# A change to a kernel

A Trainium2 kernel in Tile for eight cores. Each change is traced through the code before it is run; then its result is given, and at the end why.

## The inputs

From the reference program:

~~~python
D_MODEL = 1024
BATCH = 1
SEQ = 2048
DEPTH = 1
HEAD_DIM = 64
RWKV_HEADS = 8
RWKV_WIDTH = RWKV_HEADS * HEAD_DIM
DECAY_LORA = 32
AAA_LORA = 32
ATTN_HEADS = 8
ATTN_WIDTH = ATTN_HEADS * HEAD_DIM
MIX_WIDTH = RWKV_WIDTH + ATTN_WIDTH
Q_RANK = 256
KV_RANK = 128
IDX_HEADS = 4
IDX_DIM = 64
TOPK_MAX = 256
Q_BLOCK = 128
NORM_EPS = 1e-6
LN_EPS = 1e-5
GN_EPS = 64e-5
SHIFT_SIZES = [RWKV_WIDTH, RWKV_WIDTH, RWKV_WIDTH, DECAY_LORA, AAA_LORA]
SHIFT_COLS = sum(SHIFT_SIZES)
IN_SIZES = [SHIFT_COLS, RWKV_WIDTH, Q_RANK, KV_RANK, IDX_DIM, IDX_HEADS, ATTN_WIDTH]
IN_COLS = sum(IN_SIZES)
SHIFT_SPLITS = np.cumsum(SHIFT_SIZES)[:-1].tolist()
IN_SPLITS = np.cumsum(IN_SIZES)[:-1].tolist()
kernel_name = "hymba_rwkv7_dsa_hybrid"
_drawn_inputs = setup_float32
def setup_float32(seed: int = 0) -> dict:
    key = jax.random.key(0)
    ks = jax.random.split(key, 24)
    L = DEPTH
    f32 = jnp.float32
    nrm = lambda k, shape, scale: scale * jax.random.normal(k, shape, f32)
    gain = lambda k, shape: 1.0 + 0.05 * jax.random.normal(k, shape, f32)
    hd = (L, RWKV_HEADS, HEAD_DIM)
    return {
        "x": nrm(ks[0], (BATCH, SEQ, D_MODEL), 1.0),
        "norm_g": gain(ks[1], (L, D_MODEL)),
        "w_in": nrm(ks[2], (L, D_MODEL, IN_COLS), D_MODEL ** -0.5),
        "mu_shift": jax.random.uniform(ks[3], (L, SHIFT_COLS), f32),
        "w0": jax.random.uniform(ks[4], (L, RWKV_WIDTH), f32, -2.0, 2.0),
        "w_up": nrm(ks[5], (L, DECAY_LORA, RWKV_WIDTH), 0.5 * DECAY_LORA ** -0.5),
        "a0": nrm(ks[6], (L, RWKV_WIDTH), 0.5),
        "a_up": nrm(ks[7], (L, AAA_LORA, RWKV_WIDTH), 0.5 * AAA_LORA ** -0.5),
        "k_k": 0.85 + 0.05 * jax.random.normal(ks[8], hd, f32),
        "k_a": gain(ks[9], hd),
        "r_k": nrm(ks[10], hd, 0.1),
        "gn_g": gain(ks[11], hd),
        "gn_b": nrm(ks[12], hd, 0.02),
        "q_norm_g": gain(ks[13], (L, Q_RANK)),
        "kv_norm_g": gain(ks[14], (L, KV_RANK)),
        "w_uq": nrm(ks[15], (L, Q_RANK, ATTN_WIDTH), Q_RANK ** -0.5),
        "w_uk": nrm(ks[16], (L, ATTN_HEADS, KV_RANK, HEAD_DIM), KV_RANK ** -0.5),
        "w_uv": nrm(ks[17], (L, ATTN_HEADS, KV_RANK, HEAD_DIM), KV_RANK ** -0.5),
        "w_qidx": nrm(ks[18], (L, Q_RANK, IDX_HEADS * IDX_DIM), Q_RANK ** -0.5),
        "kidx_g": gain(ks[19], (L, IDX_DIM)),
        "kidx_b": nrm(ks[20], (L, IDX_DIM), 0.02),
        "w_out": nrm(ks[21], (L, MIX_WIDTH, D_MODEL), MIX_WIDTH ** -0.5),
        "final_g": gain(ks[22], (D_MODEL,)),
    }
def setup_float32(seed=0):
    import zlib
    import numpy as np
    out = dict(_drawn_inputs(seed))
    spreads = {}
    factors = {'k_k': 200.0,
     'gn_g': 9.408,
     'gn_b': 24.479,
     'q_norm_g': 6.994,
     'kv_norm_g': 8.0,
     'kidx_g': 7.665,
     'kidx_b': 8.0,
     'w_up': 2.828,
     'k_a': 2.845,
     'r_k': 2.78}
    for name, (base, spread) in spreads.items():
        noise = np.random.default_rng([zlib.crc32(name.encode()), seed]).standard_normal(out[name].shape)
        drawn = base * np.exp(spread * noise) if base else spread * noise
        out[name] = __import__('jax').numpy.asarray(drawn.astype(out[name].dtype))
    for name, factor in factors.items():
        out[name] = (out[name] * factor).astype(out[name].dtype)
    return out
def setup_inputs():
    return {k: jnp.asarray(v).astype(jnp.bfloat16) for k, v in setup_float32(0).items()}
~~~

## The kernel

This version passes the check below. Parts that the changes do not touch are left out, as marked.

~~~python
import math
import concourse.bass as bass
from concourse import mybir
F32 = mybir.dt.float32
I32 = mybir.dt.int32
BF = mybir.dt.bfloat16
H = mybir.dt.float16
AF = mybir.ActivationFunctionType
OP = mybir.AluOpType
AX = mybir.AxisListType
ALL = ("core_a", "core_b", "hbm")
G8 = [list(range(8))]
NIT = 13
DBG = None
def input_shard_spec():
    return {
        "w_up": (None, None, ALL),
        "a_up": (None, None, ALL),
        "w0": (None, ALL),
        "a0": (None, ALL),
        "k_k": (None, ALL, None),
        "k_a": (None, ALL, None),
        "r_k": (None, ALL, None),
        "gn_g": (None, ALL, None),
        "gn_b": (None, ALL, None),
    }
def kernel(tc, ins, outs):
    nc = tc.nc
    V, S, P, G, Q = nc.vector, nc.scalar, nc.tensor, nc.gpsimd, nc.sync
    out = outs[0]
    def dbg(name, ap):
        if DBG is not None:
            t = nc.dram_tensor("dbg_" + name, list(ap.shape), ap.dtype)
            nc.sync.dma_start(out=t[tuple(slice(None) for _ in ap.shape)], in_=ap)
            DBG.append(name)
    def act(o, i, f, **kw):
        return S.activation(out=o, in_=i, func=f, **kw)
    def stt(o, a, s, b, o0, o1, eng=None, **kw):
        return (eng or V).scalar_tensor_tensor(out=o, in0=a, scalar=s, in1=b, op0=o0, op1=o1, **kw)
    def ts(o, a, s1, o0, s2=None, o1=None, eng=None, **kw):
        e = eng or V
        if o1 is None:
            return e.tensor_scalar(out=o, in0=a, scalar1=s1, scalar2=None, op0=o0, **kw)
        return e.tensor_scalar(out=o, in0=a, scalar1=s1, scalar2=s2, op0=o0, op1=o1, **kw)
    def tt(o, a, b, op, eng=None):
        return (eng or V).tensor_tensor(out=o, in0=a, in1=b, op=op)
    def opn(name, **kw):
        cm = tc.sbuf_pool(name=name, bufs=kw.pop("bufs", 1), reuse_waits="tile")
        return cm, cm.__enter__()
    def bcast(dst, src, repeat, pat="R p f -> S p R f", a2a=False):
        with tc.collective(replica_groups=G8, shared_outs=[dst[:]], sems=1) as cc:
            (sem,) = cc.sems
            nd = len(dst.shape) - 2
            names = " ".join("abcd"[:nd])
            d = dst[:].rearrange("p r %s -> p r (%s)" % (names, names)) if nd > 1 else dst[:]
            kw = {"rearrange": pat} if a2a else {"repeat": pat}
            inc = cc.remote_dma_broadcast_einops(d, src, remote_sem=sem, **kw)
            cc.wait_inc(sem, inc, acquire=[dst[:]])
    def a2a_rows(dst, src):
        with tc.collective(replica_groups=G8, shared_outs=[dst[:]], sems=1) as cc:
            (sem,) = cc.sems
            inc = 0
            for g_ in range(2):
                inc += cc.remote_dma_broadcast_einops(dst[:, :, g_, :], src[g_ * 64:(g_ + 1) * 64, :, :, :], remote_sem=sem,
                                                      rearrange="R f S h t -> S (h f) R t")
            cc.wait_inc(sem, inc, acquire=[dst[:]])
    with (
        tc.sbuf_pool(name="c", bufs=1) as C,
# ... lines 69 to 73 left out
    ):
        def dm(dt=F32):
            return PS.tile([128, 512 if dt == F32 else 1024], dt, tag="dm", name="dm")
        def rm(dt=F32):
            return PR.tile([128, 512 if dt == F32 else 1024], dt, tag="rm", name="rm")
        cmS, SP = opn("S")
# ... lines 80 to 84 left out
        xo = C.tile([128, 2, 1024], BF, name="xo")
        Q.dma_start(out=xo[:, 0, :], in_=x[bass.ds(pid * 128, 128), :])
        Q.dma_start(out=xo[:, 1, :], in_=x[bass.ds((pid + 4) % 8 * 128 + 1024, 128), :])
        def wload(lo, hi, name, tag=None):
            t = A.tile([128, 8, 512 if tag else hi - lo], BF, tag=tag or name, name=name)
            Q.dma_start(out=t[:, :, 0:hi - lo], in_=wink[:, :, lo:hi])
            return t
# ... lines 92 to 95 left out
        wuq = A.tile([128, 2, 512], BF, name="wuq")
        Q.dma_start(out=wuq[:], in_=ins["w_uq"][0].rearrange("(k p) c -> p k c", p=128))
        wuk = A.tile([128, 8, 64], BF, name="wuk")
        Q.dma_start(out=wuk[:], in_=ins["w_uk"][0].rearrange("h r d -> r h d"))
        idf = C.tile([128, 128], F32, name="idf")
        V.memset(idf[:], 0.0)
        G.affine_select(out=idf[:], in_=idf[:], compare_op=OP.not_equal, fill=1.0, base=0,
                        pattern=[[-1, 128]], channel_multiplier=1)
        grow = A.tile([128, 1024], BF, name="grow")
        G.dma_start(out=grow[:], in_=ins["norm_g"][0].partition_broadcast(128))
        idh = C.tile([128, 128], H, name="idh")
        V.tensor_copy(out=idh[:], in_=idf[:])
        idb = C.tile([128, 128], BF, name="idb")
        V.tensor_copy(out=idb[:], in_=idf[:])
        gq = A.tile([128, 256], F32, name="gq")
        G.dma_start(out=gq[:], in_=ins["q_norm_g"][0].partition_broadcast(128))
        gkv = A.tile([128, 256], F32, name="gkv")
        G.dma_start(out=gkv[:, 0:128], in_=ins["kv_norm_g"][0].partition_broadcast(128))
        G.dma_start(out=gkv[:, 128:192], in_=ins["kidx_g"][0].partition_broadcast(128))
        G.dma_start(out=gkv[:, 192:256], in_=ins["kidx_b"][0].partition_broadcast(128))
        wqi = A.tile([128, 2, 256], F32, name="wqi")
        G.dma_start(out=wqi[:], in_=ins["w_qidx"][0].rearrange("(k p) c -> p k c", p=128))
        mhalf = C.tile([128, 4], F32, name="mhalf")
        V.memset(mhalf[:], -0.5)
        rows = C.tile([32, 128], BF, name="rows")
        V.memset(rows[:], 0.0)
        wup = C.tile([128, 64], BF, name="wup")
        aup = C.tile([128, 64], BF, name="aup")
# ... lines 124 to 129 left out
        Q.dma_start(out=rows[3:4, :].rearrange("a (h c) -> a h c", h=2), in_=mu[:, 1536:1600].unsqueeze(1).broadcast_to([1, 2, 64]))
# ... lines 131 to 137 left out
        wuv = C.tile([128, 8, 64], BF, name="wuv")
        Q.dma_start(out=wuv[:], in_=ins["w_uv"][0].rearrange("h r d -> r h d"))
        def rsq(dst, src, n, div, eps):
            t = W2.tile([128, 4], F32, tag="rs", name="rs")
            ts(t[:, 0:n], src, 1.0 / div, OP.mult, eps, OP.add)
            tt(dst, t[:, 0:n], mhalf[:, 0:n], OP.pow, eng=G)
        ssq = C.tile([128, 2], F32, name="ssq")
        ro = C.tile([128, 2], F32, name="ro")
        xhT = A.tile([128, 8, 256], H, name="xhT")
        xlT = A.tile([128, 8, 256], H, name="xlT")
        for i in range(2):
            act(W2.tile([128, 1024], BF, tag="bl", name="junk")[:], xo[:, i, :], AF.Square, accum_out=ssq[:, i:i + 1])
            rsq(ro[:, i:i + 1], ssq[:, i:i + 1], 1, 1024.0, 1e-6)
        for i in range(2):
            xn = A.tile([128, 1024], F32, tag="xn", name="xn", bufs=2)
            xh = A.tile([128, 1024], H, tag="xh", name="xh", bufs=2)
            xl = A.tile([128, 1024], H, tag="xl", name="xl", bufs=2)
# ... lines 155 to 162 left out
        po = A.tile([128, 2, 452], F32, name="po")
# ... lines 164 to 170 left out
        ag = C.tile([128, 7, 128], H, name="ag")
# ... lines 172 to 177 left out
        sq4 = C.tile([128, 4], F32, name="sq4")
        rq4 = C.tile([128, 4], F32, name="rq4")
        bst = C.tile([128, 2, 6], F32, name="bst")
        bag = C.tile([128, 2, 2], F32, name="bag")
        rk2 = C.tile([128, 2], F32, name="rk2")
        for i in range(2):
            act(W2.tile([128, 1024], BF, tag="bl", name="junk")[:, 0:256], po[:, i, 0:256], AF.Square, accum_out=sq4[:, i:i + 1])
            act(W2.tile([128, 1024], BF, tag="bl", name="junk")[:, 0:128], po[:, i, 256:384], AF.Square, accum_out=sq4[:, 2 + i:3 + i])
# ... lines 186 to 190 left out
        cq = A.tile([128, 2, 256], F32, name="cq")
        kn = A.tile([128, 2, 64], F32, name="kn")
        k2 = A.tile([128, 2, 128], H, name="k2")
# ... lines 194 to 204 left out
        V.tensor_copy(out=ag[:, 0:4, :], in_=pt[:, 0:512].rearrange("p (a t) -> p a t", a=4))
        ev = C.tile([128, 8, 7, 128], H, name="ev")
        bcast(ev, ag[:].rearrange("p a t -> p (a t)"), True)
        id2 = C.tile([128, 64], BF, name="id2")
        tt(id2[:], idf[:, 0:64], idf[:, 64:128], OP.add)
        m2 = C.tile([128, 128], BF, name="m2")
        ml = C.tile([128, 64], BF, name="ml")
# ... lines 212 to 221 left out
        blk = C.tile([128, 128], BF, name="blk")
# ... lines 223 to 225 left out
        i8 = C.tile([128, 8], F32, name="i8")
        G.iota(i8[:], pattern=[[1, 8]], base=0, channel_multiplier=0, allow_small_or_imprecise_dtypes=True)
        ip = C.tile([128, 1], F32, name="ip")
        G.iota(ip[:], pattern=[[0, 1]], base=0, channel_multiplier=1, allow_small_or_imprecise_dtypes=True)
        pv = V.partition_id()
        pf = C.tile([128, 1], F32, name="pf")
        V.tensor_copy(out=pf[:], in_=i8[:, bass.ds(pv, 1)])
        f1 = C.tile([128, 1], F32, name="f1")
        nf = C.tile([128, 1], F32, name="nf")
        ts(f1[:], pf[:], 3.5, OP.is_lt)
        ts(nf[:], pf[:], 3.5, OP.is_gt)
        tA = C.tile([128, 1], F32, name="tA")
        tB = C.tile([128, 1], F32, name="tB")
        tX = C.tile([128, 1], F32, name="tX")
# ... lines 240 to 243 left out
        tmpc = C.tile([128, 1], F32, name="tmpc")
# ... lines 245 to 248 left out
        tB2 = C.tile([128, 1], F32, name="tB2")
        ts(tB2[:], tB[:], -1024.0, OP.add)
        offX = C.tile([128, 1], F32, name="offX")
# ... lines 252 to 254 left out
        col = C.tile([128, 32], F32, name="col")
        V.tensor_copy(out=col[:], in_=ppb[:, 0:32])
        c1mu = C.tile([128, 4], F32, name="c1mu")
        ts(c1mu[:], col[:, 0:4], -1.0, OP.mult, 1.0, OP.add)
        hw0 = C.tile([128, 2], F32, name="hw0")
        ts(hw0[:], col[:, 4:6], 0.5, OP.mult)
        c1ka = C.tile([128, 1], F32, name="c1ka")
        ts(c1ka[:], col[:, 7:8], -1.0, OP.mult, 1.0, OP.add)
        nkk = C.tile([128, 1], F32, name="nkk")
        ts(nkk[:], col[:, 6:7], -1.0, OP.mult)
        wi = C.tile([128, 2, 4], F32, name="wi")
        sg = C.tile([128, 3, 4], F32, name="sg")
        aw = C.tile([128, 2, 4], F32, name="aw")
# ... lines 268 to 271 left out
        tmp4 = C.tile([128, 4], F32, name="tmp4")
# ... lines 273 to 276 left out
        cqT = A.tile([128, 2, 256], F32, name="cqT")
        cqTh = A.tile([128, 2, 256], H, name="cqTh")
# ... lines 279 to 284 left out
        q2 = A.tile([128, 2, 4, 2, 2, 64], H, name="q2")
        qiT = C.tile([128, 3, 4, 2, 128], H, tag="qiT", name="qiT")
        for i in range(2):
# ... lines 288 to 290 left out
            qs = W2.tile([128, 4, 64], F32, tag="qs", name="qs")
# ... lines 292 to 302 left out
        def blend(dst, a, b, n):
            t = W2.tile([128, 1024], H, tag="bl", name="bl")
            ts(t[:, 0:n], a, nf[:], OP.mult)
            stt(dst, b, f1[:], t[:, 0:n], OP.mult, OP.add)
# ... lines 307 to 309 left out
        wukT = A.tile([128, 4, 128], BF, name="wukT")
# ... lines 311 to 313 left out
        V.tensor_copy(out=wukT[:], in_=pt[:, 0:512].rearrange("p (c r) -> p c r", c=4))
        qT = A.tile([128, 4, 256], H, name="qT")
        for c in range(4):
            mm = dm()
            for kt in range(2):
                P.matmul(mm[:, 0:256], lhsT=wuq[:, kt, c * 128:(c + 1) * 128], rhs=cqTh[:, kt, :], start=(kt == 0), stop=(kt == 1))
            act(qT[:, c, :], mm[:, 0:256], AF.Copy)
        qaT = C.tile([128, 3, 8, 128], H, name="qaT")
        for h in range(8):
            o = (h % 2) * 64
            mm = dm()
            P.matmul(mm[:, 0:256], lhsT=wukT[o:o + 64, h // 2, :], rhs=qT[o:o + 64, h // 2, :], start=True, stop=True)
            act(qaT[:, 0:2, h, :], mm[:, 0:256].rearrange("p (i t) -> p i t", i=2), AF.Copy, scale=0.125)
        blend(qaT[:, 2, :, :].rearrange("p h t -> p (h t)"), qaT[:, 0, :, :].rearrange("p h t -> p (h t)"),
              qaT[:, 1, :, :].rearrange("p h t -> p (h t)"), 1024)
        wga = wload(2564, 3076, "wga", "wA")
        def pairs(ws, dp):
            t = A.tile([128, 8, 2, 2, 64], BF, tag="wx", name="wx", bufs=4)
            for g_, w in enumerate(ws):
                V.tensor_copy(out=t[:, :, :, g_, :], in_=w[:, :, dp * 128:(dp + 1) * 128].rearrange("p k (d f) -> p k d f", d=2))
            return t
        def projs(t):
            mm = rm()
            for d2 in range(2):
                for k in range(8):
                    P.matmul(mm[:, d2 * 256:(d2 + 1) * 256], lhsT=t[:, k, d2, :, :].rearrange("p g f -> p (g f)"),
                             rhs=xhT[:, k, :], start=(k == 0), stop=(k == 7))
            return mm
        with tc.issue_after(last_x.ins):
            wx1 = [pairs((wr, wk), dp) for dp in range(4)]
        wv = wload(1024, 1536, "wv", "wB")
        wg = wload(1600, 2112, "wg", "wC")
        snd1 = A.tile([128, 8, 2, 128], H, name="snd1")
        for dp in range(4):
# ... lines 348 to 351 left out
            else:
                act(o, mm[:], AF.Copy)
        rcv1 = C.tile([128, 8, 2, 128], H, name="rcv1")
        a2a_rows(rcv1, snd1)
        wx2 = [pairs((wv, wg), dp) for dp in range(4)]
        rcv2 = C.tile([128, 8, 2, 128], H, name="rcv2")
        ga = C.tile([128, 4, 256], BF, name="ga")
        def vg_steps():
            snd2 = A.tile([128, 8, 2, 128], H, name="snd2")
            for dp in range(4):
                mm = projs(wx2[dp])
                o = snd2[:, dp * 2:dp * 2 + 2, :, :].rearrange("p a b t -> p (a b t)")
                th = W2.tile([128, 1024], H, tag="bl", name="thg")[:, 0:512]
                act(th[64:128, :], mm[64:128, :], AF.Tanh, scale=0.5)
                act(o[0:64, :], mm[0:64, :], AF.Copy)
                stt(o[64:128, :], th[64:128, :], 1.0, mm[64:128, :], OP.add, OP.mult)
                yield
            a2a_rows(rcv2, snd2)
            for c in range(4):
# ... lines 371 to 373 left out
                th = W2.tile([128, 1024], H, tag="bl", name="thg")[:, 0:512]
                act(th[:, 0:256], mm[:, 0:256], AF.Tanh, scale=0.5)
                stt(ga[:, c, :], th[:, 0:256], 1.0, mm[:, 0:256], OP.add, OP.mult)
                yield
        vg = vg_steps()
        I8 = C.tile([128, 8, 64], BF, name="I8")
        for j in range(8):
            G.tensor_copy(out=I8[:, j, :], in_=id2[:])
        T1 = 1024
        qsel = {0: 0, 1: 1, 2: 1, 3: 1, 4: 2}
        kX = C.tile([128, 2, 4, 128], H, name="kX")
        mb = SP.tile([128, 5, 512], BF, name="mb")
        def keyAP(u, a):
            if u == 0 or u == 1:
                return ev[:, 0:4, 2 * a, :]
            if u == 2:
                return ev[:, 4:8, 2 * a, :]
            if u == 3:
                return ev[:, 4:8, 2 * a + 1, :]
            return kX[:, a, :, :]
        def fl(t, s):
            return t[:, s, :].rearrange("p u n -> p (u n)")
        regs = ((0, slice(0, 1)), (1, slice(1, 4)), (2, slice(4, 5)))
        ikpn = SP.tile([128, 2, 640], F32, tag="Pm", name="ikpn", bufs=2)
        ik = ikpn[:, 0, 0:512]
        G.iota(ik, pattern=[[1, 512]], base=0, channel_multiplier=0, allow_small_or_imprecise_dtypes=True)
        tie = SP.tile([128, 5, 512], F32, tag="sm", name="tie", bufs=2)
        for j, off in enumerate((1.0, 513.0, 1025.0, offX[:])):
            ts(tie[:, j, :], ik, off, OP.add, -1e-30, OP.mult, eng=G)
        SC = SP.tile([128, 5, 512], F32, tag="sm", name="SC", bufs=2)
        mab = C.tile([128, 5], F32, name="mab")
        mabs = C.tile([128, 1], F32, name="mabs")
        pen = {0: tA, 3: tB2, 4: tX}
        tsel = {0: 0, 1: 0, 2: 1, 3: 2, 4: 3}
        tq = C.tile([128, 3], F32, name="tq")
        tm_ = C.tile([128, 3], F32, name="tm_")
        uu = C.tile([128, 3], F32, name="uu")
        Ls = C.tile([128, 3], F32, name="Ls")
        ge0 = C.tile([128, 3], F32, name="ge0")
        on3 = C.tile([128, 3], F32, name="on3")
        V.memset(on3[:], 1.0)
        V.memset(tq[:], 0.0)
        thA = C.tile([128, 1], F32, name="thA")
        ts(thA[:], nf[:], 512.0, OP.mult)
        hf1 = C.tile([128, 1], F32, name="hf1")
        ts(hf1[:], f1[:], -0.5, OP.mult)
        iB = C.tile([128, 1], F32, name="iB")
        ts(iB[:], f1[:], 256.0, OP.mult, -256.0, OP.add)
        gx = C.tile([128, 2], F32, name="gx")
        ts(gx[:, 0:1], f1[:], -1e30, OP.mult)
        ts(gx[:, 1:2], nf[:], -1e30, OP.mult)
        def dsa_steps():
            for u in (0, 1, 2, 3, 4):
                sel = qsel[u]
                if u == 2:
                    for a in range(2):
                        blend(kX[:, a, :, :], ev[:, 4:8, 2 * a, :], ev[:, 0:4, 2 * a + 1, :], 512)
                for h in range(4):
                    mm = dm()
                    for j in range(2):
                        P.matmul(mm[:], lhsT=qiT[:, sel, h, j, :], rhs=keyAP(u, 0), start=(j == 0), stop=(j == 1))
                    rl = W2.tile([128, 512], F32, tag="rl", name="rl")
# ... lines 436 to 439 left out
                if u in pen:
                    pn = ikpn[:, 1, 0:512]
                    ts(pn, ik, pen[u][:], OP.is_gt, -1e30, OP.mult, eng=G)
                    tt(SC[:, u, :], SC[:, u, :], pn, OP.add, eng=G)
            yield "e"
            V.tensor_reduce(out=mabs[:], in_=mab[:], axis=AX.X, op=OP.max)
            ts(mabs[:], mabs[:], 1.01, OP.mult, 1e-20, OP.add)
            jab = SP.tile([128, 5, 512], BF, tag="Pm", name="jab", bufs=2)
            jb = jab[:, 0:3, :].rearrange("p u n -> p (u n)")
            ja = jab[:, 3, :]
            for it in range(NIT):
                c3t = W2.tile([128, 3], F32, tag="c3", name="c3t")
                act(ja, SC[:, 0, :], AF.Sign, scale=-1.0, bias=tq[:, 0:1], accum_out=c3t[:, 0:1])
                act(ja, SC[:, 4, :], AF.Sign, scale=-1.0, bias=tq[:, 2:3], accum_out=c3t[:, 2:3])
                V.tensor_scalar(out=jb, in0=fl(SC, regs[1][1]), scalar1=tq[:, 1:2], scalar2=iB[:], op0=OP.is_ge, op1=OP.add, accum_out=c3t[:, 1:2])
                if it >= 2:
# ... lines 456 to 458 left out
                gA = W2.tile([128, 2], F32, tag="gA", name="gA")
                stt(gA[:, 0:1], c3t[:, 2:3], nf[:], c3t[:, 0:1], OP.mult, OP.add)
                stt(gA[:, 1:2], c3t[:, 2:3], hf1[:], c3t[:, 1:2], OP.mult, OP.add)
                u_o = ge0 if it == 0 else uu
                stt(u_o[:, 0:1], gA[:, 0:1], thA[:], Lu[:, 0:1], OP.is_le, OP.mult)
                stt(u_o[:, 1:2], gA[:, 1:2], 0.0, Lu[:, 1:2], OP.is_ge, OP.mult)
                ts(u_o[:, 2:3], u_o[:, 0:1], nf[:], OP.mult)
                stt(u_o[:, 2:3], u_o[:, 1:2], f1[:], u_o[:, 2:3], OP.mult, OP.add)
                if it == 0:
                    ts(tq[:], on3[:], -1e-26, OP.mult)
                elif it == 1:
                    d10 = C.tile([128, 3], F32, name="d10")
                    n1 = C.tile([128, 3], F32, name="n1")
                    wd = C.tile([128, 3], F32, name="wd")
# ... lines 473 to 485 left out
            lo3 = C.tile([128, 3], F32, name="lo3")
            hi3 = C.tile([128, 3], F32, name="hi3")
            tt(lo3[:], tq[:], Ls[:], OP.subtract)
            tt(hi3[:], tq[:], Ls[:], OP.add)
            thr = C.tile([128, 3], F32, name="thr")
            cH = C.tile([128, 3], F32, name="cH")
            top = C.tile([128, 3, 8], F32, name="top")
            tpc = C.tile([128, 2, 16], F32, name="tpc")
            tp8 = C.tile([128, 2, 8], F32, name="tp8")
            for j, s in regs:
                nn = (s.stop - s.start) * 512
                big = SP.tile([128, 5, 512], F32, tag="sm", name="big", bufs=2)[:].rearrange("p u n -> p (u n)")[:, 0:nn]
# ... lines 498 to 501 left out
            rr = C.tile([128, 2], F32, name="rr")
            stt(rr[:, 0:1], cH[:, 2:3], nf[:], cH[:, 0:1], OP.mult, OP.add)
            stt(rr[:, 1:2], cH[:, 2:3], f1[:], cH[:, 1:2], OP.mult, OP.add)
            ts(rr[:], rr[:], -1.0, OP.mult, 255.0, OP.add)
            oh = C.tile([128, 8], F32, name="oh")
            th2 = C.tile([128, 2], F32, name="th2")
            mk2 = C.tile([128, 2], F32, name="mk2")
# ... lines 509 to 519 left out
            ts(thr[:, 0:2], thr[:, 0:2], -1e29, OP.max)
            tt(thr[:, 2:3], thr[:, 0:1], nf[:], OP.mult)
            stt(thr[:, 2:3], thr[:, 1:2], f1[:], thr[:, 2:3], OP.mult, OP.add)
            for j, s in regs:
                ts(fl(mb, s), fl(SC, s), thr[:, j:j + 1], OP.is_lt, -1e30, OP.mult)
# ... lines 525 to 528 left out
        def adv(g):
            return next(g, "end")
        def region():
            return tc.manual_schedule(engines={P.engine, S.engine, V.engine})
        with region():
            for n_ in range(12):
                adv(dsa)
# ... lines 536 to 540 left out
        def v3(t):
            return t[:].rearrange("p (c t) -> p c t", t=64)
        R = {}
        def rwkv_steps(K):
            def rt(name, dt=H, tag=None):
                return K.tile([128, T1], dt, name=name, tag=tag or name)
            def shift1(nm, src, mj):
                u_ = K.tile([128, 1025], H, tag="u", name="u_", bufs=2)
                o = rt("xs_" + nm)
                ts(u_[:, 1:1025].rearrange("p (r t) -> p r t", r=8), src, col[:, mj:mj + 1], OP.mult)
                Q.dma_start(out=u_[64:128, 512:513], in_=u_[0:64, 1024:1025])
                G.memset(u_[0:64, 0:1], 0.0)
                V.tensor_copy(out=u_[64:128, 0:1], in_=u_[64:128, 1024:1025])
                act(o[:].rearrange("p (r t) -> p r t", r=8), src, AF.Copy, scale=c1mu[:, mj:mj + 1])
                return u_, o
            def shift2(uo):
                tt(uo[1][:], uo[1][:], uo[0][:, 0:1024], OP.add)
                return uo[1]
            a_ = shift1("wa", ev[:, :, 6, :], 3)
            yield "D"
            b_ = shift1("k", rcv1[:, :, 1, :], 1)
# ... lines 562 to 573 left out
            for ch in range(2):
                sl = slice(ch * 512, ch * 512 + 512)
                for lh, rh, bi, dst in ((aup, waS, 1, aT), (wup, Twa, 0, s1)):
                    mm = rm()
                    for hf in range(2):
                        r = slice(hf * 64, hf * 64 + 64)
                        P.matmul(mm[r, :], lhsT=lh[r, :], rhs=rh[r, sl], start=True, stop=True)
                    act(dst[:, sl], mm[:], AF.Tanh, scale=0.5, bias=hw0[:, bi:bi + 1])
                yield "A"
            sqk = rt("sqk", BF)
            act(sqk[:], kS[:], AF.Square, scale=col[:, 6:7])
            yield "D"
            ts(s1[:], s1[:], 1.0, OP.add)
            rst = rt("rst", BF)
            G.memset(rst[:], 1.0)
            G.memset(rst[:].rearrange("p (c t) -> p c t", t=64)[:, :, 0:1], 0.0)
            rn = rt("rn", F32, tag="fR")
            for ch in range(2):
                sl = slice(ch * 512, ch * 512 + 512)
                mm = rm()
                P.matmul(mm[:], lhsT=blk[:], rhs=sqk[:, sl], start=True, stop=True)
                ts(rn[:, sl], mm[:], 1e-24, OP.max, 2.0 ** 30, OP.mult)
            yield "D"
            csum = rt("csum", F32, tag="fC")
            V.tensor_tensor_scan(out=csum[:], data0=rst[:], data1=s1[:], initial=0.0, op0=OP.mult, op1=OP.add)
            yield "A"
            act(rn[:], rn[:], AF.Ln)
            act(rn[:], rn[:], AF.Exp, scale=-0.5, bias=15.0 * math.log(2.0))
            yield "D"
            aTn = rt("aTn", tag="fT")
            ts(aTn[:], aT[:], -0.5, OP.mult, -0.5, OP.add)
            a2 = rt("a2", tag="fT2")
            hka = C.tile([128, 2], F32, name="hka")
# ... lines 607 to 613 left out
            Ep = K.tile([128, 16, 65], BF, name="Ep")
            V.memset(Ep[:, :, 0:1], 1.0)
            c3 = csum[:].rearrange("p (c t) -> p c t", t=64)
            Em = rt("Em", BF)
            act(Em[:], csum[:], AF.Exp, scale=cdec)
            act(Ep[:, :, 1:65], c3, AF.Exp, scale=-cdec)
            Epc = C.tile([128, 16], F32, name="Epc")
            act(Epc[:], c3[:, :, 63], AF.Exp, scale=-cdec)
            PCx = C.tile([128, 32], F32, name="PCx")
            for hf in range(2):
                for par in range(2):
                    src = Epc[hf * 64:hf * 64 + 64, :].rearrange("p (m a) -> p m a", a=2)[:, :, par]
                    dst = PCx[(1 - par) * 64:(1 - par) * 64 + 64, hf * 16:hf * 16 + 16].rearrange("p (m a) -> p m a", a=2)[:, :, par]
                    Q.dma_start(out=dst, in_=src)
            yield "D"
            rkp = rt("rkp", BF)
            tt(rkp[:], rS[:], km[:], OP.mult, eng=G)
            kkn = rt("kkn")
            stt(kkn[:], kS[:], nkk[:], rn[:], OP.mult, OP.mult)
            yield "D"
# ... lines 634 to 638 left out
            AR = K.tile([128, 2, 16, 64], BF, name="AR")
# ... lines 640 to 644 left out
            F = K.tile([128, 16, 128], BF, name="F")
            Vm = K.tile([128, 16, 64], BF, tag="aT", name="Vm")
            Bm = K.tile([128, 16, 64], BF, tag="xs_k", name="Bm")
            Km = K.tile([128, 16, 64], BF, tag="km", name="Km")
            def tmaj(src, dst, dt, idn, eng):
                pt = rm(dt)
                for m in range(8):
                    if src is None:
                        i_ = AR[:, 0, 2 * m:2 * m + 2, :].rearrange("p a t -> p (a t)")
                    else:
                        i_ = src[:, m * 128:(m + 1) * 128]
                    P.transpose(out=pt[:, m * 128:(m + 1) * 128], in_=i_, identity=idn[:])
                o = dst[:, :, 0:64].rearrange("p (h m) f -> p m h f", h=2)
                i_ = pt[:].rearrange("p (m h f) -> p m h f", h=2, f=64)
                if eng == "D":
                    V.tensor_copy(out=o, in_=i_)
                else:
                    act(o, i_, AF.Copy)
            LB = K.tile([128, 16, 2, 64], BF, name="LB")
            KB = K.tile([128, 16, 2, 64], BF, name="KB")
            N1 = K.tile([128, 16, 64], BF, tag="u", name="N1", bufs=2)
            def gram(src, dst, q):
                mm = rm()
                for j in range(4):
                    u = q * 4 + j
                    hf, m = u // 8, u % 8
                    hr = slice(hf * 64, hf * 64 + 64)
                    for par in range(2):
                        c = m * 2 + par
                        P.matmul(mm[par * 64:par * 64 + 64, j * 128:(j + 1) * 128], lhsT=src[hr, c * 64:(c + 1) * 64],
                                 rhs=AR[hr, :, c, :], start=True, stop=True)
                tt(dst[:, q * 4:(q + 1) * 4, :, :].rearrange("p u a t -> p u (a t)"),
                   mm[:].rearrange("p (u x) -> p u x", u=4), m2[:].unsqueeze(1).broadcast_to([128, 4, 128]), OP.mult)
            yield "D"
# ... lines 679 to 714 left out
            XT = K.tile([128, 16, 64], BF, tag="rst", name="XT")
# ... lines 716 to 720 left out
            def vS_():
                return vst["v"]
            for lev in range(5):
# ... lines 724 to 726 left out
                if lev < 4:
                    nT = K.tile([128, 16, 64], BF, tag=("fT", "fT2")[lev % 2], name="nT")
                    batch(lambda q, per, mm: V.tensor_copy(out=nT[:, q * per:(q + 1) * per, :], in_=mm), gN, gT)
                yield "A"
                nN = K.tile([128, 16, 64], BF, tag="u", name="nN", bufs=2)
                batch(lambda q, per, mm: act(nN[:, q * per:(q + 1) * per, :], mm, AF.Copy), gT, gN)
                yield "D"
                if lev == 0:
# ... lines 735 to 739 left out
                nX = K.tile([128, 16, 64], BF, tag=("kkn", "rst")[lev % 2], name="nX")
                batch(lambda q, per, mm: act(nX[:, q * per:(q + 1) * per, :], mm, AF.Copy),
                      lambda u, r, t=nN: t[r, u, :], lambda u, r, t=XT: t[r, u, :],
                      add=lambda q, r, t=XT: t[r, q * 8:(q + 1) * 8, :])
                if lev == 3:
                    batch(lambda q, per, mm: act(F[:, q * per:(q + 1) * per, 64:128], mm, AF.Copy),
                          lambda u, r: KB[r, u, 0, :], lambda u, r: Vm[r, u, :])
                yield "D"
                XT = nX
                curN, curT = nN, nT
            vS = vst["v"]
            WU = K.tile([128, 16, 128], BF, tag="fC", name="WU")
            batch(lambda q, per, mm: act(WU[:, q * per:(q + 1) * per, :], mm, AF.Copy) if q % 2 else
                  V.tensor_copy(out=WU[:, q * per:(q + 1) * per, :], in_=mm),
                  lambda u, r: XT[r, u, :], lambda u, r: F[r, u, :], n=128)
            yield "A"
            GT = K.tile([128, 16, 64], BF, tag="fA", name="GT")
            batch(lambda q, per, mm: act(GT[:, q * per:(q + 1) * per, :], mm, AF.Copy),
                  lambda u, r: WU[r, u, 0:64], lambda u, r: Bm[r, u, :], add=lambda q, r: I8[r, :, :])
            yield "A"
            Qm = K.tile([128, 16, 64], BF, tag="Em", name="Qm")
            for q in range(2):
                mm = rm()
                for par in range(2):
                    r = slice(par * 64, par * 64 + 64)
                    P.matmul(mm[r, :], lhsT=idb[:, q * 64:q * 64 + 64], rhs=AR[:, 1, par::2, :], start=True, stop=False)
                    for j in range(8):
                        u = q * 8 + j
                        P.matmul(mm[r, j * 64:(j + 1) * 64], lhsT=WU[r, u, 0:64], rhs=LB[r, u, 1, :], start=False, stop=(j == 7))
                act(Qm[:, q * 8:(q + 1) * 8, :], mm[:].rearrange("p (u x) -> p u x", u=8), AF.Copy)
            yield "C"
            Mb = K.tile([128, 32, 64], BF, tag="F", name="Mb")
            V.memset(Mb[0:64, 0, :], 0.0)
            for c in range(31):
                hf, cc_ = pos(c)
                hn, cn_ = pos(c + 1)
                m, par = cc_ // 2, cc_ % 2
                u = hf * 8 + m
                r = slice(par * 64, par * 64 + 64)
# ... lines 779 to 781 left out
                P.matmul(pc[r2, 0:64], lhsT=Km[r, u, :], rhs=Vm[r, u, :], start=False, stop=False)
                P.matmul(pc[r2, 0:64], lhsT=GT[r, u, :], rhs=Mb[r, hf * 16 + cc_, :], start=False, stop=True)
                pcc = PCx[r2, hf * 16 + cc_:hf * 16 + cc_ + 1]
                act(Mb[r2, hn * 16 + cn_, :], pc[r2, 0:64], AF.Copy, scale=pcc)
                yield "C"
            R.update(WU=WU, Qm=Qm, Vm=Vm, KB=KB, LB=LB, rkp=rkp, vS=vS, rt=rt, Mb=Mb)
        def pos(c):
            hf, x_ = c // 16, c % 16
            return hf, (x_ if hf == 0 else (x_ + 8) % 16)
        mx = C.tile([128, 8, 5], F32, name="mx")
        nA = C.tile([128, 8], F32, name="nA")
        nX = C.tile([128, 8], F32, name="nX")
        nB = C.tile([128, 8], F32, name="nB")
        fX = C.tile([128, 8], F32, name="fX")
        gb = C.tile([128, 3], F32, name="gb")
        ts(gb[:, 0:1], f1[:], -2e30, OP.mult)
        ts(gb[:, 1:2], nf[:], -2e30, OP.mult)
        ts(gb[:, 2:3], f1[:], -1.0, OP.mult)
        ol = SP.tile([128, 2, 8, 128], H, name="ol")
        rl8 = C.tile([128, 8, 2], F32, name="rl8")
        pX = {}
        def logits(dst, h, u, init):
            mm = dm()
            P.matmul(mm[:], lhsT=qaT[:, qsel[u], h, :], rhs=keyAP(u, 1), start=True, stop=True)
            V.tensor_tensor_reduce(out=dst, in0=mm[:], in1=mb[:, u, :], scale=1.0, scalar=init,
                                   op0=OP.add, op1=OP.max, accum_out=mx[:, h, u:u + 1])
        def flip(srcs, eng):
            pt = PT.tile([128, 1024], H, tag="tp", name="tp")
            pT = SP.tile([128, 1024], H, tag="pT", name="pT", bufs=3)
            for ui, s_ in enumerate(srcs):
                for b in range(4):
                    P.transpose(out=pt[:, (ui * 4 + b) * 128:(ui * 4 + b + 1) * 128], in_=s_[:, b * 128:(b + 1) * 128], identity=idh[:])
            w_ = len(srcs) * 512
            if eng == "A":
                act(pT[:, 0:w_], pt[:, 0:w_], AF.Copy)
            else:
                V.tensor_copy(out=pT[:, 0:w_], in_=pt[:, 0:w_])
            return pT
        def att_A():
            px = C.tile([128, 1536], F32, tag="qiT", name="px")[:, 0:1032].rearrange("p (h c) -> p h c", h=8)
            pX["t"] = px
            def tailA(g, Pm):
                for hh in range(2):
                    h = g * 2 + hh
                    pT = flip([Pm[:, hh * 2, :], Pm[:, hh * 2 + 1, :]], "DA"[hh])
                    yield
                    pov = PO.tile([128, 2, 129], F32, tag="po", name="pov")
                    for i, us in enumerate((((0, 0), (1, 12)), ((1, 16),))):
                        for n_, (j, kb0) in enumerate(us):
                            for b in range(4):
                                P.matmul(pov[:, i, :], lhsT=pT[:, (j * 4 + b) * 128:(j * 4 + b + 1) * 128], rhs=cv[:, kb0 + b, :],
                                         start=(n_ == 0 and b == 0), stop=(n_ == len(us) - 1 and b == 3))
                    yield
                    act(px[:, h, :], pov[:, 1, :], AF.Copy)
                    V.reciprocal(out=rl8[:, h, 0:1], in_=pov[:, 0, 128:129])
                    ts(ol[:, 0, h, :], pov[:, 0, 0:128], rl8[:, h, 0:1], OP.mult)
                    yield
            prev = None
            for g in range(4):
                sm = SP.tile([128, 5, 512], F32, tag="sm", name="sm", bufs=2)
                Pm = SP.tile([128, 5, 512], H, tag="Pm", name="Pm", bufs=2)
                hs = slice(g * 2, g * 2 + 2)
                for hh in range(2):
                    for j, u in enumerate((0, 4)):
                        logits(sm[:, hh * 2 + j, :], g * 2 + hh, u, -3e38)
                        if prev is not None:
                            next(prev, None)
                        yield
                stt(nA[:, hs], mx[:, hs, 4], gb[:, 0:1], mx[:, hs, 0], OP.add, OP.max)
                ts(nX[:, hs], mx[:, hs, 4], gb[:, 2:3], OP.mult)
                ts(nA[:, hs], nA[:, hs], -1.0, OP.mult)
                stt(nX[:, hs], nA[:, hs], nf[:], nX[:, hs], OP.mult, OP.add)
                if prev is not None:
                    for _ in prev:
                        yield
                for hh in range(2):
                    for j, nb_ in enumerate((nA, nX)):
                        h = g * 2 + hh
                        act(Pm[:, hh * 2 + j, :], sm[:, hh * 2 + j, :], AF.Exp, bias=nb_[:, h:h + 1])
                        yield
                prev = tailA(g, Pm)
            for _ in prev:
                yield
        cmE, E = opn("E")
        wo1 = E.tile([128, 8, 1024], BF, name="wo1")
        wo2 = E.tile([128, 4, 1024], BF, name="wo2")
        fg = E.tile([128, 1024], BF, name="fg")
        yaT = E.tile([128, 4, 256], BF, name="yaT")
        cv = E.tile([128, 20, 129], H, name="cv")
        yr = E.tile([128, 8, 128], BF, name="yr")
        cmK, K = opn("K")
        wo = ins["w_out"][0]
        for hf in range(2):
            Q.dma_start(out=wo1[hf * 64:hf * 64 + 64, :, :], in_=wo[0:512, :].rearrange("(h p) c -> p h c", p=64))
        Q.dma_start(out=wo2[:], in_=wo[512:1024, :].rearrange("(h p) c -> p h c", p=128))
        G.dma_start(out=fg[:], in_=ins["final_g"][:].partition_broadcast(128))
        G.memset(cv[:, :, 128:129], 1.0)
        G.tensor_copy(out=cv[:, 0:8, 0:128], in_=ev[:, :, 4, :])
        G.tensor_copy(out=cv[:, 8:12, 0:128], in_=ev[:, 4:8, 5, :])
        ts(cv[:, 12:16, 0:128], ev[:, 4:8, 4, :], nf[:], OP.mult, eng=G)
        ts(cv[:, 16:20, 0:128], ev[:, 0:4, 5, :], f1[:], OP.mult, eng=G)
        ts(cv[:, 12:16, 128:129], cv[:, 12:16, 128:129], nf[:], OP.mult, eng=G)
        ts(cv[:, 16:20, 128:129], cv[:, 16:20, 128:129], f1[:], OP.mult, eng=G)
        with region():
            rw = rwkv_steps(K)
            nd = adv(dsa)
            nr = adv(rw)
            while nd != "end" or nr not in ("end", "C"):
                if nd == "end":
# ... lines 891 to 901 left out
                            nr = adv(rw)
                    nd = adv(dsa)
                else:
                    if nr == "D":
                        nr = adv(rw)
                    nd = adv(dsa)
            for _ in range(8):
                nr = adv(rw)
            at = att_A()
            na = adv(at)
            while nr != "end" or na != "end":
                nr = adv(rw)
                na = adv(at)
        WU, Qm, Vm, KB, LB, rkp, vS, rt, Mb = (R[k_] for k_ in ("WU", "Qm", "Vm", "KB", "LB", "rkp", "vS", "rt", "Mb"))
        yS = rt("yS", F32, tag="fR")
        for par in range(2):
            mm = rm()
            r = slice(par * 64, par * 64 + 64)
            for m in range(8):
                for hf in range(2):
# ... lines 922 to 924 left out
                    P.matmul(o, lhsT=Vm[r, u, :], rhs=KB[r, u, 1, :], start=False, stop=False)
                    P.matmul(o, lhsT=Mb[r, hf * 16 + m * 2 + par, :], rhs=Qm[r, u, :], start=False, stop=True)
            act(yS[:].rearrange("p (m a t) -> p m a t", a=2, t=64)[:, :, par, :], mm[:].rearrange("p (m t) -> p m t", m=8), AF.Copy)
        dbg("yS", yS[:])
        blm = C.tile([128, 128], F32, name="blm")
        ts(blm[:], blk[:], 1.0 / 64.0, OP.mult)
        blmb = C.tile([128, 128], BF, name="blmb")
        ts(blmb[:], blk[:], 1.0 / 64.0, OP.mult)
        rkl = C.tile([128, 128], BF, name="rkl")
# ... lines 934 to 938 left out
        y3 = K.tile([128, 8, 128], BF, tag="xs_r", name="y3")
        gneps = C.tile([128, 1], F32, name="gneps")
        V.memset(gneps[:], 64e-5)
        for ch in range(2):
# ... lines 943 to 948 left out
            P.matmul(mm[:], lhsT=blmb[:], rhs=ysq[:, sl], start=True, stop=True)
            act(rstd[:, sl], mm[:], AF.Ln, bias=gneps[:])
        rsb = rt("rsb", BF, tag="fT")
        act(rsb[:], rstd[:], AF.Exp, scale=-0.5)
        tt(yc[:], yc[:], rsb[:], OP.mult)
        ts(yc[:], yc[:], col[:, 9:10], OP.mult, col[:, 10:11], OP.add)
# ... lines 955 to 964 left out
        cmL, L = opn("L")
        zo = L.tile([128, 2, 1024], F32, name="zo")
        sz = C.tile([128, 2, 2], F32, name="sz")
        rz = C.tile([128, 2], F32, name="rz")
        o2 = out[0]
        def zo_head(i):
            r = slice(i * 64, i * 64 + 64)
            for nh in range(2):
                cs = slice(nh * 512, nh * 512 + 512)
                mm = rm()
                for h in range(8):
                    P.matmul(mm[:], lhsT=yr[r, h, :], rhs=wo1[r, h, cs], start=(h == 0), stop=(h == 7))
                tt(zo[:, i, cs], mm[:], xo[:, i, cs], OP.add)
        def finish(i):
            pt = PT.tile([128, 1024], H, tag="tp", name="tp")
            for h in range(8):
                P.transpose(out=pt[:, h * 128:(h + 1) * 128], in_=ol[:, i, h, :], identity=idh[:])
            olT = SP.tile([128, 1024], H, tag="pT", name="olT", bufs=3)
# ... lines 983 to 990 left out
            ob = L.tile([128, 1024], BF, name="ob%d" % i)
            for nh in range(2):
# ... lines 993 to 997 left out
                act(W2.tile([128, 1024], BF, tag="bl", name="junk")[:, 0:512], zo[:, i, cs], AF.Square, accum_out=sz[:, i, nh:nh + 1])
            t = W2.tile([128, 4], F32, tag="rs", name="rs")
            tt(t[:, 0:1], sz[:, i, 0:1], sz[:, i, 1:2], OP.add)
            rsq(rz[:, i:i + 1], t[:, 0:1], 1, 1024.0, 1e-6)
            stt(ob[:], zo[:, i, :], rz[:, i:i + 1], fg[:], OP.mult, OP.mult)
            fin = L.tile([128, 8, 1024], BF, name="fin%d" % i)
            bcast(fin, ob[:], True)
# ... lines 1005 to 1009 left out
        def exps_B(g):
            Pms = []
            hs = slice(g * 2, g * 2 + 2)
            sms = []
            for hh in range(2):
                h = g * 2 + hh
                sm = L.tile([128, 3, 512], F32, tag="sm3", name="sm3", bufs=3)
                for u in (1, 2, 3):
                    logits(sm[:, u - 1, :], h, u, -3e38 if u == 1 else mx[:, h, u - 1:u])
                sms.append(sm)
            stt(nB[:, hs], mx[:, hs, 4], gb[:, 1:2], mx[:, hs, 3], OP.add, OP.max)
            stt(fX[:, hs], mx[:, hs, 4], gb[:, 1:2], nB[:, hs], OP.add, OP.subtract)
            ts(nB[:, hs], nB[:, hs], -1.0, OP.mult)
            act(fX[:, hs], fX[:, hs], AF.Exp)
            for hh in range(2):
                h = g * 2 + hh
                Pm = SP.tile([128, 5, 512], H, tag="Pm", name="Pm", bufs=2)
                act(Pm[:, 0:3, :], sms[hh][:], AF.Exp, bias=nB[:, h:h + 1])
                Pms.append(Pm)
            return Pms
        def tail_B(g, Pms):
            t0 = flip([Pms[0][:, 0, :], Pms[0][:, 1, :]], "D")
            t1 = flip([Pms[0][:, 2, :], Pms[1][:, 2, :]], "A")
            t2 = flip([Pms[1][:, 0, :], Pms[1][:, 1, :]], "D" if g % 2 else "A")
            pov = PO.tile([128, 2, 129], F32, tag="po", name="pov")
            for hh in range(2):
                h = g * 2 + hh
                a_, o_ = ((t0, 0), (t2, 4))[hh]
                for b in range(12):
                    l_ = a_[:, b * 128:(b + 1) * 128] if b < 8 else t1[:, (o_ + b - 8) * 128:(o_ + b - 7) * 128]
                    P.matmul(pov[:, hh, :], lhsT=l_, rhs=cv[:, b, :], start=(b == 0), stop=(b == 11))
                tmp = W2.tile([128, 129], F32, tag="mrg", name="mrg")
                stt(tmp[:], pX["t"][:, h, :], fX[:, h:h + 1], pov[:, hh, :], OP.mult, OP.add)
                V.reciprocal(out=rl8[:, h, 1:2], in_=tmp[:, 128:129])
                ts(ol[:, 1, h, :], tmp[:, 0:128], rl8[:, h, 1:2], OP.mult)
# ... lines 1045 to 1060 left out
~~~

## The check

Each version is built for the chip and then run in the instruction-level simulator with its race detector on. The run must end, and the outputs must be finite and agree with the reference within bounds. A version can fail by a data race, a semaphore race, a deadlock, NaN or inf, wrong values, a read of memory that it has not written, or a refusal by the build. The simulator fills memory that was never written with NaN and refuses most reads of bytes that still belong to an earlier tile. Tile gives a tile its slot at its first write; tiles of one tag take their slots in the order in which the code first writes them, while other ready work may be reordered; a deadlock over slots is found when the kernel is built.

## Change 1, to the kernel above

~~~diff
--- before.py
+++ after.py
@@ -548,9 +548,9 @@
                 u_ = K.tile([128, 1025], H, tag="u", name="u_", bufs=2)
                 o = rt("xs_" + nm)
                 ts(u_[:, 1:1025].rearrange("p (r t) -> p r t", r=8), src, col[:, mj:mj + 1], OP.mult)
-                Q.dma_start(out=u_[64:128, 512:513], in_=u_[0:64, 1024:1025])
-                G.memset(u_[0:64, 0:1], 0.0)
+                V.memset(u_[0:64, 0:1], 0.0)
                 V.tensor_copy(out=u_[64:128, 0:1], in_=u_[64:128, 1024:1025])
+                V.tensor_copy(out=u_[64:128, 512:513], in_=u_[0:64, 1024:1025])
                 act(o[:].rearrange("p (r t) -> p r t", r=8), src, AF.Copy, scale=c1mu[:, mj:mj + 1])
                 return u_, o
             def shift2(uo):
@@ -586,7 +586,16 @@
             ts(s1[:], s1[:], 1.0, OP.add)
             rst = rt("rst", BF)
             G.memset(rst[:], 1.0)
-            G.memset(rst[:].rearrange("p (c t) -> p c t", t=64)[:, :, 0:1], 0.0)
+            last_ms = G.memset(rst[:].rearrange("p (c t) -> p c t", t=64)[:, :, 0:1], 0.0)
+            with tc.issue_after(last_ms.ins):
+                G.dma_start(out=fg[:], in_=ins["final_g"][:].partition_broadcast(128))
+                G.memset(cv[:, :, 128:129], 1.0)
+                G.tensor_copy(out=cv[:, 0:8, 0:128], in_=ev[:, :, 4, :])
+                G.tensor_copy(out=cv[:, 8:12, 0:128], in_=ev[:, 4:8, 5, :])
+                ts(cv[:, 12:16, 0:128], ev[:, 4:8, 4, :], nf[:], OP.mult, eng=G)
+                ts(cv[:, 16:20, 0:128], ev[:, 0:4, 5, :], f1[:], OP.mult, eng=G)
+                ts(cv[:, 12:16, 128:129], cv[:, 12:16, 128:129], nf[:], OP.mult, eng=G)
+                ts(cv[:, 16:20, 128:129], cv[:, 16:20, 128:129], f1[:], OP.mult, eng=G)
             rn = rt("rn", F32, tag="fR")
             for ch in range(2):
                 sl = slice(ch * 512, ch * 512 + 512)
@@ -624,7 +633,7 @@
                 for par in range(2):
                     src = Epc[hf * 64:hf * 64 + 64, :].rearrange("p (m a) -> p m a", a=2)[:, :, par]
                     dst = PCx[(1 - par) * 64:(1 - par) * 64 + 64, hf * 16:hf * 16 + 16].rearrange("p (m a) -> p m a", a=2)[:, :, par]
-                    Q.dma_start(out=dst, in_=src)
+                    V.tensor_copy(out=dst, in_=src)
             yield "D"
             rkp = rt("rkp", BF)
             tt(rkp[:], rS[:], km[:], OP.mult, eng=G)
@@ -769,7 +778,7 @@
                 act(Qm[:, q * 8:(q + 1) * 8, :], mm[:].rearrange("p (u x) -> p u x", u=8), AF.Copy)
             yield "C"
             Mb = K.tile([128, 32, 64], BF, tag="F", name="Mb")
-            V.memset(Mb[0:64, 0, :], 0.0)
+            act(Mb[0:64, 0, :], I8[0:64, 0, :], AF.Copy, scale=0.0)
             for c in range(31):
                 hf, cc_ = pos(c)
                 hn, cn_ = pos(c + 1)
@@ -874,14 +883,6 @@
         for hf in range(2):
             Q.dma_start(out=wo1[hf * 64:hf * 64 + 64, :, :], in_=wo[0:512, :].rearrange("(h p) c -> p h c", p=64))
         Q.dma_start(out=wo2[:], in_=wo[512:1024, :].rearrange("(h p) c -> p h c", p=128))
-        G.dma_start(out=fg[:], in_=ins["final_g"][:].partition_broadcast(128))
-        G.memset(cv[:, :, 128:129], 1.0)
-        G.tensor_copy(out=cv[:, 0:8, 0:128], in_=ev[:, :, 4, :])
-        G.tensor_copy(out=cv[:, 8:12, 0:128], in_=ev[:, 4:8, 5, :])
-        ts(cv[:, 12:16, 0:128], ev[:, 4:8, 4, :], nf[:], OP.mult, eng=G)
-        ts(cv[:, 16:20, 0:128], ev[:, 0:4, 5, :], f1[:], OP.mult, eng=G)
-        ts(cv[:, 12:16, 128:129], cv[:, 12:16, 128:129], nf[:], OP.mult, eng=G)
-        ts(cv[:, 16:20, 128:129], cv[:, 16:20, 128:129], f1[:], OP.mult, eng=G)
         with region():
             rw = rwkv_steps(K)
             nd = adv(dsa)
@@ -905,7 +906,7 @@
                     if nr == "D":
                         nr = adv(rw)
                     nd = adv(dsa)
-            for _ in range(8):
+            for _ in range(25):
                 nr = adv(rw)
             at = att_A()
             na = adv(at)
@@ -1013,7 +1014,7 @@
             sms = []
             for hh in range(2):
                 h = g * 2 + hh
-                sm = L.tile([128, 3, 512], F32, tag="sm3", name="sm3", bufs=3)
+                sm = SP.tile([128, 5, 512], F32, tag="sm", name="sm", bufs=2)
                 for u in (1, 2, 3):
                     logits(sm[:, u - 1, :], h, u, -3e38 if u == 1 else mx[:, h, u - 1:u])
                 sms.append(sm)
@@ -1024,7 +1025,7 @@
             for hh in range(2):
                 h = g * 2 + hh
                 Pm = SP.tile([128, 5, 512], H, tag="Pm", name="Pm", bufs=2)
-                act(Pm[:, 0:3, :], sms[hh][:], AF.Exp, bias=nB[:, h:h + 1])
+                act(Pm[:, 0:3, :], sms[hh][:, 0:3, :], AF.Exp, bias=nB[:, h:h + 1])
                 Pms.append(Pm)
             return Pms
         def tail_B(g, Pms):
~~~

### Trace

1. The diff, hunk by hunk.
   - `shift1`: the queue DMA into `u_[64:128, 512:513]` becomes a Vector copy placed after the column-0 copy; the memset of `u_[0:64, 0:1]` moves from Pool to Vector.
   - After `rst`: eight Pool statements writing `fg` and `cv` are emitted here inside `tc.issue_after(last_ms.ins)`.
   - `PCx`: four queue DMAs become Vector copies.
   - `Mb[0:64, 0, :]`: a Vector memset becomes a ScalarE Copy of `I8` with `scale=0.0`.
   - The old `fg`/`cv` block before the region is removed.
   - `range(8)` becomes `range(25)` ahead of `att_A`.
   - `exps_B`: `sm` moves from `L`, tag `sm3`, 3 slots of [128,3,512], to `SP`, tag `sm`, 2 slots of [128,5,512]; the Exp reads `[:, 0:3, :]`.

2. `shift1`, values. `ts(u_[:, 1:1025]...)` is the first write and fills columns 1 to 1024 on all 128 partitions. Then column 0 of partitions 0-63 gets 0, column 0 of partitions 64-127 gets column 1024 of the same partitions, and column 512 of partitions 64-127 gets column 1024 of partitions 0-63. Does the new place of the column-512 write alter what the column-0 copy reads? That copy reads column 1024 and writes column 0, neither of which is column 512. The final bytes equal those of the old order.

3. `shift1`, legality and order. Input starts at partition 0, output at 64, both fp16 [64,1]. The Trainium skill's VectorE page keeps separate start quadrants for the last input and last output of an instruction, so differing starts are an expected form; the hang it warns of needs two SBUF tensor inputs in different quadrants, and a copy has one. That page also warns that a same-engine read straight after a write may be stale without a semaphore; all accesses are to the one tile `u_`, and Tile tracks RAW and WAW per tile and emits those waits. `shift2` reads `uo[0][:, 0:1024]`, covering columns 0 and 512, later on Vector with the same tracking. Closed.

4. `u_` slots. Tag `u` has 2 slots. A third `u_` needs the first released by its `shift2` reader, on Vector. The removed queue and Pool accessors only shorten the release list.

5. `fg`/`cv`, names. Does the generator see `cv` and `fg`? `rwkv_steps` is a closure over `kernel`'s locals, and `rw = rwkv_steps(K)` runs after `fg = E.tile(...)` and `cv = E.tile(...)`. The body runs only on `adv(rw)`, later still. `ev`, `nf`, `f1` were all written before. `G.memset` must return an object with `.ins`; `last_x.ins` is already used in that way, though the line that makes `last_x` is left out.

6. `fg`/`cv`, first reads. `cv` is read by `tailA` and `tail_B`, `fg` by `finish`. The first loop runs at least until `nr` is `"end"` or `"C"`; the first `"C"` is yielded after `Qm`, well past `rst`. So the eight statements are traced before `att_A` emits anything. Coverage: memset of column 128 for all 20 blocks, data blocks 0-7, 8-11, 12-15 and 16-19, then the scaling of column 128 for 12-15 and 16-19. All of `cv[20,129]` is written. No `yield` sits inside the `with`, so the added edges catch only these Pool instructions.

7. Could the new edges close a cycle? They run from the second `rst` memset to later Pool work. Pool is not in `manual_schedule(engines={P, S, V})`. The `rst` memsets need only the `rst` slot, whose first use this is under that tag as printed. The `cv` copies need only finished data. The `rkp` product on Pool is behind them at worst in the queue, needing `rS` and `km`; that delays Vector or PE but does not make the `cv` copies wait on either. No cycle. Space is unchanged, since the tiles themselves did not move.

8. `PCx`. For `hf=0, par=0` the source is `Epc[0:64]` even columns and the destination `PCx[64:128]` columns 0,2,..,14. For `hf=0, par=1` the destination is `PCx[0:64]` columns 1,3,..,15. `hf=1` takes `Epc[64:128]` to columns 16-31 in the same manner. These are the access patterns the DMAs had, with 64 partitions starting at 0 or 64 and fp32 on both sides; the partition is dim 0 alone. `Epc` comes from an Exp on ScalarE issued before in program order, so Vector waits on it, and that Exp needs `csum` from the earlier scan. `pcc = PCx[r2, ...]` reads later. The definition of `r2` is left out, but the bytes in `PCx` are identical to before.

9. `Mb` seed. Who writes `I8[0:64, 0, :]`? The Pool loop `G.tensor_copy(out=I8[:, j, :], in_=id2[:])`, j from 0 to 7, long before. `id2` is 0 or 1, so 0.0 times it is 0, not NaN. This is now the first write to `Mb`, which takes the slot of `F` (16*128 = 32*64 = 2048 elements). `F` is last read, in the printed lines, by the `WU` matmuls, which precede `GT` and `Qm` on PE; the ScalarE Copy comes after the `Qm` evacuations in ScalarE order. Trip c=0 has r = 0:64 and column 0, which this Copy supplies through a tracked wait. Trip c=30 writes the last column. Closed.

10. `range(25)`. After the first `"C"`, advance 1 does the seed and c=0 and yields; advance 25 ends c=24. Six links, c=25 to 30, remain for the mixed loop, then `R.update` and `"end"`. `adv` returns `"end"` again on an exhausted generator, and `att_A` continues alone. Nothing in `att_A` feeds the chain. The bank that holds `pc` is on a left-out line; each link still ends in its own ScalarE read before the next, so only the mix changes.

11. `exps_B` slots. Does 2 slots suffice? Each call makes two `sm` tiles, `hh=0` and `hh=1`, both read by the Exps of the same call. For g=0 they replace the last two `att_A` tiles, whose readers are the Exps in `att_A`, earlier. For g=1 the first `logits` on Vector waits for the g=0 Exp on ScalarE, traced earlier; for g=3 likewise against g=2. Could that Exp be stuck behind `Pm`? Its `Pm` has 2 slots of its own, unchanged, freed by the flips; the order of calls is left out. The Exp for g precedes any `sm` of g+1 in each engine's order, so the new wait points backward only. `sm` of one call never needs a third slot.

12. `exps_B` bytes. `logits` fills indices 0, 1, 2 for u=1,2,3; the Exp reads `[:, 0:3, :]`. Indices 3 and 4 are unwritten and unread. `SP` is open, as `Pm` and `olT` come from it there. `L` loses 3 tiles of 6144 bytes; `SP` grows by nothing.

13. Weighing. No step left an open fault. The riskiest new access is the two-slot `sm` in `exps_B`, closed by `act(Pm[:, 0:3, :], sms[hh][:, 0:3, :], ...)` in the same call; next is the partition-shifted Vector copy, closed in step 3. The forecast is a pass, with residual doubt over the left-out callers.

Verdict before the run: it passes the check (chance of passing: 84 in 100).

### Result

The version passed the check.

## Why change 1 passed

A near version read memory that it had not written, or went out of bounds:

~~~text
concourse.bass_interp.WorkerFailure: Worker process crashed during simulation: 1 (exit code 1), 2 (exit code 1), 3 (exit code 1), 4 (exit code 1), 5 (exit code 1), 6 (exit code 1), 7 (exit code 1), 8 (exit code 1)
Worker 1 raised RuntimeError: Attempt to read data for sbuf tensor cv_922 (id: 160) accessed memory that's potentially conflicting with
- grow_140 (line 104, id: 14)
(The other workers' errors are in this exception's `raised`, and on stderr.)
~~~

From that version to this one:

~~~diff
--- before.py
+++ after.py
@@ -587,5 +587,14 @@
             rst = rt("rst", BF)
             G.memset(rst[:], 1.0)
-            R["rst"] = G.memset(rst[:].rearrange("p (c t) -> p c t", t=64)[:, :, 0:1], 0.0)
+            last_ms = G.memset(rst[:].rearrange("p (c t) -> p c t", t=64)[:, :, 0:1], 0.0)
+            with tc.issue_after(last_ms.ins):
+                G.dma_start(out=fg[:], in_=ins["final_g"][:].partition_broadcast(128))
+                G.memset(cv[:, :, 128:129], 1.0)
+                G.tensor_copy(out=cv[:, 0:8, 0:128], in_=ev[:, :, 4, :])
+                G.tensor_copy(out=cv[:, 8:12, 0:128], in_=ev[:, 4:8, 5, :])
+                ts(cv[:, 12:16, 0:128], ev[:, 4:8, 4, :], nf[:], OP.mult, eng=G)
+                ts(cv[:, 16:20, 0:128], ev[:, 0:4, 5, :], f1[:], OP.mult, eng=G)
+                ts(cv[:, 12:16, 128:129], cv[:, 12:16, 128:129], nf[:], OP.mult, eng=G)
+                ts(cv[:, 16:20, 128:129], cv[:, 16:20, 128:129], f1[:], OP.mult, eng=G)
             rn = rt("rn", F32, tag="fR")
             for ch in range(2):
@@ -905,13 +914,4 @@
                 nr = adv(rw)
                 na = adv(at)
-        with tc.issue_after(R["rst"].ins):
-            G.dma_start(out=fg[:], in_=ins["final_g"][:].partition_broadcast(128))
-            G.memset(cv[:, :, 128:129], 1.0)
-            G.tensor_copy(out=cv[:, 0:8, 0:128], in_=ev[:, :, 4, :])
-            G.tensor_copy(out=cv[:, 8:12, 0:128], in_=ev[:, 4:8, 5, :])
-            ts(cv[:, 12:16, 0:128], ev[:, 4:8, 4, :], nf[:], OP.mult, eng=G)
-            ts(cv[:, 16:20, 0:128], ev[:, 0:4, 5, :], f1[:], OP.mult, eng=G)
-            ts(cv[:, 12:16, 128:129], cv[:, 12:16, 128:129], nf[:], OP.mult, eng=G)
-            ts(cv[:, 16:20, 128:129], cv[:, 16:20, 128:129], f1[:], OP.mult, eng=G)
         WU, Qm, Vm, KB, LB, rkp, vS, rt, Mb = (R[k_] for k_ in ("WU", "Qm", "Vm", "KB", "LB", "rkp", "vS", "rt", "Mb"))
         yS = rt("yS", F32, tag="fR")
~~~

The place most easily broken is `cv`: its only writers now sit inside a generator, and its first reader outside that Pool block is `tailA`, in `P.matmul(pov[:, i, :], lhsT=pT[...], rhs=cv[:, kb0 + b, :], ...)`. What keeps it right is that the Pool block stands in `rwkv_steps` straight after `last_ms = G.memset(...)`, before the `"C"` at which the first loop can stop. `at = att_A()` comes after that loop, so every `cv` write is traced before any matmul's read of `cv`, and Tile's access history makes the read wait for it.

The near version held the same eight statements after `na = adv(at)`, when the matmuls of `att_A` were already traced. `tc.issue_after(R["rst"].ins)` adds only a queue edge behind the memset; it cannot put a write ahead of a read traced earlier. Those reads found no writer, and the message says `cv_922` was read where the bytes might still belong to `grow_140`, the `A` tile `grow`. The message does not name the reading instruction; likely it is that matmul.

The deciding rule comes from the code and the message: for most reads, the bytes that a read covers must be written through that tile, in trace order before the read.

On a chip. No chip run of this version is shown, and a pass in the simulator leaves that open.

The trace in hindsight. The forecast was right. Step 6 decided it: the eight statements are traced before `att_A` emits anything, and it recounts the coverage of `cv` fully. The result settles the partition-shifted Vector copies, the ScalarE seed of `Mb`, the two-slot `sm` and the 25 advances, for the simulator only.

One detail is false. Step 9: "Trip c=30 writes the last column". `pos(31)` gives hf 1, cc 7, so c=30 writes column 23 of `Mb`; column 31 is written at c=22. The conclusion of that step does not depend on it.

Steps 5, 8, 10 and 11 rested in part on left-out lines: the making of `last_x`, `r2`, the bank of `pc`, and the order of the `exps_B` calls.

To carry over. When writes to a tile are moved into or past generator code, check that they are traced before the first traced read of that tile; an `issue_after` edge orders the engine queue and does not supply a missing earlier writer.
